# A change to a kernel

A Trainium2 kernel in raw Bass. Each change is traced through the code before it is run; then its result is given, and at the end why.

## The inputs

From the reference program:

~~~python
D_MODEL = 1024
BATCH = 1
SEQ = 256
DEPTH = 2
DEC_BATCH = 8
DEC_SEQ = 1
PAST_LEN = 2048
PAGE_SIZE = 128
N_EVEN = (DEPTH + 1) // 2
N_ODD = DEPTH // 2
MIX_A = D_MODEL // 2
MIX_B = D_MODEL - MIX_A
HG_HEAD_DIM = 128
HG_HEADS = MIX_A // HG_HEAD_DIM
GDN_HEAD_DIM = 128
GDN_HEADS = MIX_B // GDN_HEAD_DIM
GDN_CONV = 4
POOL_WINDOWS = (2, 4, 8, 16)
POOL_GROUPS = len(POOL_WINDOWS)
POOL_GROUP_DIM = D_MODEL // POOL_GROUPS
POOL_BUF = max(POOL_WINDOWS) - 1
D_FF = ((8 * D_MODEL // 3 + 127) // 128) * 128
IN_EVEN = 4 * MIX_A + 4 * MIX_B + 2 * GDN_HEADS
HG_CHUNK = 32
GDN_CHUNK = 64
EPS = 1e-6
kernel_name = 'hybrid_hgrn2_gdn_pool_decoder_step'
~~~

The reference program's inputs, by name, type and shape:

~~~text
x_prompt: float32 [1, 256, 1024]
x_sample: float32 [8, 1, 1024]
state_hgrn: float32 [1, 8, 4, 128, 128]
state_gdn: float32 [1, 8, 4, 128, 128]
state_gdn_conv: float32 [1, 8, 3, 1536]
state_pool: float32 [1, 8, 15, 1024]
hgrn_lb: float32 [1, 512]
w_in_even: float32 [1, 1024, 4104]
hgrn_norm_w: float32 [1, 128]
gdn_conv_w: float32 [1, 4, 1536]
gdn_a_log: float32 [1, 4]
gdn_dt_bias: float32 [1, 4]
gdn_norm_w: float32 [1, 128]
w_out_even: float32 [1, 1024, 1024]
pool_w_in: float32 [1, 1024, 1024]
pool_w_group: float32 [1, 4, 256, 256]
pool_scale: float32 [1, 1024]
norm_ffn1: float32 [2, 1024]
ffn1_w_gate: float32 [2, 1024, 2816]
ffn1_w_up: float32 [2, 1024, 2816]
ffn1_w_down: float32 [2, 2816, 1024]
norm_mix: float32 [2, 1024]
norm_ffn2: float32 [2, 1024]
ffn2_w_gate: float32 [2, 1024, 2816]
ffn2_w_up: float32 [2, 1024, 2816]
ffn2_w_down: float32 [2, 2816, 1024]
final_norm: float32 [1024]
~~~

## The kernel

This version passes the check below. Parts that the changes do not touch are left out, as marked.

~~~python
from contextlib import ExitStack
import numpy as np
import concourse.bass as bass
from concourse import mybir
F32 = mybir.dt.float32
F32R = mybir.dt.float32r
BF16 = mybir.dt.bfloat16
U16 = mybir.dt.uint16
ALU = mybir.AluOpType
ACT = mybir.ActivationFunctionType
P = 128
EPS = 1e-6
PROMPT, NSAMP = 256, 8
TOK = PROMPT + NSAMP
CH = PROMPT // P
D, DFF = 1024, 2816
KD, KF = D // P, DFF // P
BLK = 256
NB = DFF // BLK
HEADS, DH = 4, 128
MIX = D // 2
CONV = 4
CT = 3 * MIX // P
WINDOWS = (2, 4, 8, 16)
PBUF = max(WINDOWS) - 1
PAD = PBUF + 1
LEVELS = 7
# ... lines 28 to 33 stand in the diff
WO = [(0, 0), (1, 0), (0, 1), (1, 1), (2, 0), (2, 1), (3, 0), (3, 1)]
S_FFN = [0, FFN_SLOTS + 40, 2 * FFN_SLOTS + 40, 3 * FFN_SLOTS + 50]
S_PROJ = FFN_SLOTS
S_WOUT = S_PROJ + 32
S_PIN = 3 * FFN_SLOTS + 40
S_PGRP = S_PIN + 8
TOTAL = 4 * FFN_SLOTS + 50
assert S_PGRP + 2 == S_FFN[3] and S_FFN[3] + FFN_SLOTS == TOTAL
C_NORM, C_SCALE, C_CONV, C_HGN, C_GDN, NPAR = 0, 56, 64, 112, 113, 114
def build(nc, A, O_):
    (x_prompt, x_sample, state_hgrn, state_gdn, state_conv, state_pool, w_in, hgn, conv_w, a_log,
     dt_bias, gdn_n, w_out, pool_in, pool_grp, pool_scale, n_ffn1, f1g, f1u, f1d, n_mix, n_ffn2, f2g, f2u,
# ... lines 46 to 51 left out
    with ctx:
# ... lines 53 to 56 left out
        raw = sb("raw", [P, RAW, SLOT])
# ... lines 58 to 60 left out
        hn = sb("hn", [P, KD, TOK])
        rstd = sb("rstd", [P, TOK])
        ident = sb("ident", [P, P])
        mean_w = sb("mean_w", [P, P])
# ... lines 65 to 67 left out
        lvl = sb("lvl", [P, 2 * LEVELS + 1, P], BF16)
        par = sb("par", [P, NPAR])
# ... lines 70 to 74 left out
        with ExitStack() as ffn_space:
            x_hi = sb("x_hi", [P, KD, TOK], F32R, ffn_space)
            x_lo = sb("x_lo", [P, KD, TOK], F32R, ffn_space)
# ... lines 78 to 85 left out
        C = sb("C", [P, CT, TOK])
        O = sb("O", [P, KD, TOK])
        DEC = sb("DEC", [P, 8, P])
        AT = sb("AT", [P, 8, P])
        with ExitStack() as xw_space:
            xw_hi = sb("xw_hi", [P, KD, TOK], F32R, xw_space)
            xw_lo = sb("xw_lo", [P, KD, TOK], F32R, xw_space)
        TU = sb("TU", [P, 16, P])
        T = TU[:, 0:8, :]
        U = TU[:, 8:16, :]
        CROW = TU[:, :, :].rearrange("p i n -> p (i n)")[:, 0:CT * P]
        XVK = sb("XVK", [P, 24, P])
        X = XVK[:, 0:8, :]
        VT = XVK[:, 8:16, :]
# ... lines 100 to 132 left out
        SMALL = sb("SMALL", [P, 400])
# ... lines 134 to 136 left out
        ps = ctx.enter_context(nc.psum_tensor("ps", [P, 8, 512], F32))
        psA = ps[:, 4:6, :].rearrange("p b (i n) -> p (b i) n", n=P)
        psC = ps[:, 0:2, :].rearrange("p b (i n) -> p (b i) n", n=P)
        psD = ps[:, 2:4, :].rearrange("p b (i n) -> p (b i) n", n=P)
        psB = ps[:, 6:8, :].rearrange("p b (i n) -> p (b i) n", n=P)
# ... lines 142 to 152 left out
        def st(name):
            if name not in stage_sem:
                stage_sem[name] = sem(name)
            return stage_sem[name]
        block = ctx.enter_context(nc.Block())
        rstd2 = rstd[:, :].unsqueeze(1).broadcast_to([P, 2, TOK])
        def v(base, i, per):
            return base if i is None else base + i * per
        def samples_stored(eng, bufs=range(6)):
            for r in bufs:
                eng.wait_ge(st(f"samp_out{r}"), 32 if r < 2 else 16)
# ... lines 164 to 170 left out
        def _(sp):
            def load(s, src, i=None):
                if s >= RAW:
                    sp.wait_ge(lo_done, v(s - RAW + 1, i, 8))
                sp.dma_start(raw[:, s % RAW, :], src).then_inc(raw_in[s % RAW], 16)
            def cols(w, half, c0):
                return w[half * 512:(half + 1) * 512, :].rearrange("(k p) n -> p k n", p=P)[:, :, bass.ds(c0, BLK)]
            def load4(s, src, i=None):
                if s >= RAW:
                    sp.wait_ge(lo_done, v(s - RAW + 1, i, 8))
                sp.dma_start(raw[:, s % RAW, :].rearrange("p (k n) -> p k n", k=4), src)\
                    .then_inc(raw_in[s % RAW], 16)
            def ffn(n):
                s0 = S_FFN[n]
                wg, wu, wd = FFN_W[n]
                for q in range(4):
                    load4(s0 + q, cols((wg, wu)[q // 2], q % 2, 0))
                with sp.Fori(0, NB // 2) as i:
                    for q in range(8):
                        c0 = i * (2 * BLK) + (1 + q // 4) * BLK
                        load4(s0 + 4 + q, cols((wg, wu)[q // 2 % 2], q % 2, c0), i)
# ... lines 192 to 198 left out
            for n, b in enumerate(PROJ):
                for half in range(2):
                    load4(S_PROJ + 2 * n + half, cols(w_in[0], half, b * BLK))
            for q, (n, half) in enumerate(WO):
                load4(S_WOUT + q, cols(w_out[0], half, n * BLK))
# ... lines 204 to 212 stand in the diff
            def slots(lo, hi):
                for q in range(lo, hi):
                    tick(S_PROJ + q)
                    if q % 2 == 0 and q > 4:
                        evac(q // 2 - 1)
            def evac(n):
                b = PROJ[n]
                act.wait_ge(used, S_PROJ + 2 * n + 2)
# ... lines 221 to 223 left out
                A.copy(PT[:, 2 * b:2 * b + 2, :], ps[:, z:z + 2, 0:TOK]).then_inc(p_ready, 1)
            def tap0(c0):
                act.wait_ge(p_ready, c0 // 2 + 2 if c0 == 8 else (2 if c0 == 4 else 4))
                for c in range(c0, c0 + 4):
                    w = C_CONV + (CONV - 1) * CT + c
                    ins = A.activation(C[:, c, 0:PROMPT], PT[:, 16 + c, 0:PROMPT], ACT.Identity, scale=par[:, w:w + 1])
# ... lines 230 to 233 left out
            A.copy(CB[:, :, :], ps[:, 6, 0:CT * 24].rearrange("p (c r) -> p c r", c=CT)).then_inc(st("conv_hist"), 1)
# ... lines 235 to 246 left out
            A.activation(C[:, 0:8, :], C[:, 0:8, :], ACT.Silu).then_inc(st("conv_silu"), 1)
            slots(14, 15)
            act.wait_ge(st("conv_silu"), 1)
            A.activation(hn[:, :, :], C[:, 0:8, :], ACT.Square).then_inc(st("norm_sq"), 1)
            slots(15, 16)
            act.wait_ge(st("tok_T"), 1)
            A.copy(SMALL[:, 0:32], ps[:, 6, 0:32]).then_inc(st("gb_tok"), 1)
            act.wait_ge(st("conv"), 2)
            A.activation(C[:, 8:12, :], C[:, 8:12, :], ACT.Silu).then_inc(st("conv_silu"), 1)
            act.wait_ge(st("gb_rows_mm"), 1)
            A.activation(SMALL[:, 96:128], ps[:, 7, 0:32], ACT.Exp)
            A.copy(SMALL[:, 128:160], ps[:, 7, 32:64]).then_inc(st("bs"), 1)
            act.wait_ge(st("brow"), 1)
            A.activation(QE[:, :, :], psA[:, 4:8, :], ACT.Exp)
            A.activation(SMALL[:, 64:72], psA[:, :, P - 1], ACT.Exp).then_inc(st("ebl"), 1)
            slots(16, 18)
            act.wait_ge(st("ncum"), 1)
            A.activation(SMALL[:, 48:56], SMALL[:, 40:48], ACT.Exp, scale=-1.0).then_inc(st("ebt"), 1)
# ... lines 265 to 269 left out
            def decay_state(j):
                act.wait_ge(st(f"samp_in{j if j < 6 else j - 6}"), 16 if j < 6 else 32)
                h = j % 4
                for b in range(NSAMP):
                    col = SMALL[:, 96 + 8 * h + b:97 + 8 * h + b] if j < 4 else GG[:, h, PROMPT + b:PROMPT + b + 1]
# ... lines 275 to 283 left out
            qa, fa = PT[:, 0:4, :], PT[:, 4:8, :]
            qpv = QP.rearrange("p (h t) -> p h t", h=4)
            ksv = KS.rearrange("p (h t) -> p h t", h=4)
            A.activation(GG[:, :, :], fa, ACT.Sigmoid)
# ... lines 288 to 305 stand in the diff
            act.wait_ge(st("hg_in"), 1)
            A.copy(HVT, psC).then_inc(st("hvt"), 1)
            gates = [lambda: A.activation(PT[:, 12:16, :], PT[:, 12:16, :], ACT.Sigmoid),
                     lambda: A.activation(PT[:, 28:32, :], PT[:, 28:32, :], ACT.Silu).then_inc(st("gates"), 1)]
            for l in range(1, LEVELS):
                act.wait_ge(st("inv_x"), l)
                if l == 1:
                    act.wait_ge(st("inv"), 1)
                A.copy(half_cols(Xf, l, 0), half_cols(psAf, l, 0)).then_inc(st("inv_xc"), 1)
                if l <= 2:
                    gates[l - 1]()
                if l == 1:
                    act.wait_ge(st("kv3"), 1)
                    A.copy(KVH[:, 0, :], SMALL[:, 192:224])
                    A.copy(KVH[:, 1, :].rearrange("p (h b) -> p h b", h=4), PT[:, 8:12, PROMPT:TOK])\
# ... lines 321 to 326 left out
                if l < LEVELS - 1:
                    act.wait_ge(st("inv_u"), l)
                    A.copy(U[:, :, :], psC).then_inc(st("inv"), 1)
# ... lines 330 to 332 left out
            A.copy(HKT, psC).then_inc(st("hkt"), 1)
            act.wait_ge(st("hs1_mm"), 1)
            A.copy(HS1, ps[:, 2, :]).then_inc(st("hs1"), 1)
            act.wait_ge(st("s1_mm"), 1)
            A.copy(S1[:, :, :], psA[:, 0:4, :]).then_inc(st("s1"), 1)
            act.wait_ge(st("ho_mm"), 1)
            samples_stored(act, (2, 3))
            A.copy(O[:, 0:4, 0:PROMPT], psC.rearrange("p (h c) t -> p h (c t)", h=4)).then_inc(st("o_a"), 1)
# ... lines 341 to 343 left out
            A.activation(hn[:, 0:4, :], O[:, 0:4, :], ACT.Square).then_inc(st("norm_sq"), 1)
# ... lines 345 to 348 left out
            A.copy(O[:, 4:8, 0:P], psA[:, 0:4, :])
            A.copy(O[:, 4:8, P:2 * P], psA[:, 4:8, :]).then_inc(st("o_b"), 1)
            act.wait_ge(st("o_b"), 1)
            A.activation(hn[:, 4:8, :], O[:, 4:8, :], ACT.Square).then_inc(st("norm_sq"), 1)
            act.wait_ge(st("norm_ss"), 3)
            A.activation(RN2[:, :], ps[0:4, 6, 0:TOK], ACT.Sqrt, bias=eps[0:4, 0:1]).then_inc(st("norm_root"), 1)
            samples_stored(act, (4, 5))
            for k in range(KD):
                if k % 4 == 0:
                    act.wait_ge(st("o_norm"), 2 * (k // 4) + 2)
                A.copy(x_hi[:, k, :], O[:, k, :]).then_inc(st("o_hi"), 1)
            for q in range(8):
                tick(S_WOUT + q)
                if q in (3, 4):
                    norm(2, range(2 * q - 6, 2 * q - 4))
            norm(2, range(4, 8))
# ... lines 365 to 377 stand in the diff
            norm(5)
        @block.scalar
        def _(act):
            chain = [0]
            def link(ins):
                chain[0] += 1
                ins.then_inc(act_chain, 1)
                act.wait_ge(act_chain, chain[0])
            def tick(s, i=None):
                w = s + LEAD
                if w >= TOTAL:
                    return
                if w >= SPL:
# ... lines 391 to 405 stand in the diff
            def root(n):
                act.wait_ge(ss_done, n + 1)
                nc.scalar.activation(rstd[:, :], ps[:, SSB, 0:TOK], ACT.Sqrt, bias=eps[:, 0:1]).then_inc(root_done, 1)
# ... lines 409 to 414 left out
            def ffn(n):
# ... lines 416 to 421 left out
                def round_a(b, i=None):
                    act.wait_ge(prod_done, v(b + 1, i, 2))
                    f = 2 * (b - b0) if i is None else i * 4 + 2 * (b - b0)
                    nc.scalar.copy(a_hi[:, bass.ds(f, 2), :], pr[:, :, :]).then_inc(ahi_done, 1)
# ... lines 426 to 453 left out
            nc.scalar.copy(par[:, :], ps[:, 0, 0:NPAR]).then_inc(st("par_ok"), 1)
# ... lines 455 to 467 left out
            for c in range(3):
                act.wait_ge(st("y_T"), c + 1)
                n = P if c < CH else NSAMP
                src = ps[0:n, (0, 2, 4)[c]:(0, 2, 4)[c] + 2, :]
                nc.scalar.copy(PTf[0:n, c * D:(c + 1) * D].rearrange("p (a b) -> p a b", a=2), src)\
                    .then_inc(st("y_ok"), 1)
        def even_vector(dve, tick, link, residual, weighted, normed):
            V = nc.vector
            def slots(lo, hi):
                for q in range(lo, hi):
                    tick(S_PROJ + q)
            def conv(c0, n):
                dve.wait_ge(st("tap0"), n)
                for j in range(CONV - 2, -1, -1):
                    back = CONV - 1 - j
# ... lines 483 to 490 left out
            def evac(n):
                dve.wait_ge(used, S_PROJ + 2 * n + 2)
# ... lines 493 to 515 left out
            V.tensor_scalar(GB[:, 0, :], GB[:, 7, :], ab8[:, 0:1], None, ALU.add).then_inc(st("gb_u"), 1)
# ... lines 517 to 532 left out
            tmp = SMALL[:, 256:256 + CT * NSAMP].rearrange("p (c b) -> p c b", c=CT)
# ... lines 534 to 553 left out
            V.tensor_scalar(SMALL[:, 40:48], ps[:, 6, 32:40], -1.0, None, ALU.mult).then_inc(st("ncum"), 1)
# ... lines 555 to 568 left out
            link(V.tensor_tensor(DEC[:, :, :], DEC[:, :, :], upper[:, :].unsqueeze(1).broadcast_to([P, 8, P]),
                                 ALU.mult))
            for y, t0 in ((0, 4), (1, 0)):
                dve.wait_ge(st("norm_bc"), y + 1)
                V.tensor_tensor(C[:, t0:t0 + 4, :], C[:, t0:t0 + 4, :], ps[:, 4:8, 0:TOK], ALU.mult)\
# ... lines 574 to 577 left out
            for i in range(8):
                ins = V.scalar_tensor_tensor(AT[:, i, :], psA[:, i, :], SMALL[:, 72 + i:73 + i], AT[:, i, :],
                                             ALU.mult, ALU.mult)
            ins.then_inc(st("at"), 1)
            slots(24, 25)
            dve.wait_ge(st("kq_mm"), 1)
            V.tensor_tensor(DEC[:, :, :], DEC[:, :, :], psB, ALU.mult).then_inc(st("aqk"), 1)
            slots(25, 26)
# ... lines 586 to 617 stand in the diff
                    dve.wait_ge(st("kv_T"), 1)
                hi = KVH[:, :, :].bitcast(F32)
                k3, v3 = KV3[:, 0], KV3[:, 1]
                V.tensor_copy(k3[:, 0:2, :], hi[:, 0, :].unsqueeze(1).broadcast_to([P, 2, 32]))
                V.tensor_copy(v3[:, 0:3:2, :], hi[:, 1, :].unsqueeze(1).broadcast_to([P, 2, 32]))
                V.tensor_tensor(hb(k3[:, 2, :]), keys, hb(hi[:, 0, :]), ALU.subtract)
                V.tensor_tensor(hb(v3[:, 1, :]), values, hb(hi[:, 1, :]), ALU.subtract).then_inc(st("kv3"), 1)
            def kv_rows(y):
                dve.wait_ge(st("kv_T"), y + 1)
                if y:
                    dve.wait_ge(st("samp_outer"), 4)
                V.tensor_tensor(KM[:, :, :], ps[0:96, 7, 256:384].unsqueeze(1).broadcast_to([96, HEADS, P]),
                                headm[:, :].unsqueeze(2).broadcast_to([96, HEADS, P]), ALU.mult)
# ... lines 631 to 637 stand in the diff
            V.tensor_scalar(QP, QP, DH ** -0.5, None, ALU.mult).then_inc(st("hg_q"), 1)
# ... lines 639 to 644 stand in the diff
                half = 1 << l
                n = 1024 // (2 * half)
                off = sum(1024 >> (m + 1) for m in range(l))
# ... lines 648 to 654 left out
                else:
                    tv = tots[-1].rearrange("p (j two) -> p j two", two=2)
                    left, right, nxt = tv[:, :, 0], tv[:, :, 1], TOTS[:, off:off + n]
                    q4 = QP.rearrange("p (j two r) -> p j two r", two=2, r=half)[:, :, 1, :]
                    k4 = KS.rearrange("p (j two r) -> p j two r", two=2, r=half)[:, :, 0, :]
                    lb = left.unsqueeze(2).broadcast_to([P, n, half])
# ... lines 661 to 665 left out
            dve.wait_ge(used, S_PROJ + 32)
# ... lines 667 to 674 left out
            def new_state(j):
                dve.wait_ge(st("samp_dec"), j + 1)
                dve.wait_ge(st("samp_outer"), j + 1)
                V.tensor_tensor(SV(j), SV(j), psD, ALU.add).then_inc(st("samp_new"), 1)
            kv_rows(0)
            for r in range(LEVELS + 1):
                dve.wait_ge(st("hg_att"), r + 1)
                if r == 0:
                    dve.wait_ge(st("hg_merge"), 1)
                    V.copy_predicated(ATT[:, :, :], mask(2 * LEVELS), psC).then_inc(st("hg_merge"), 1)
# ... lines 685 to 691 left out
                if 1 <= r < LEVELS - 1:
                    dve.wait_ge(st("inv_t"), r)
                    merge(T, LEVELS + r, r, 0, psAf).then_inc(st("inv_tc"), 1)
                elif r == LEVELS - 1:
                    dve.wait_ge(st("inv_u"), r)
                    dve.wait_ge(st("inv"), r)
                    merge(U, r, r, 1, psAf).then_inc(st("inv"), 1)
# ... lines 699 to 711 left out
            dve.wait_ge(st("samp_read"), 8)
            V.tensor_tensor(WV[:, 2, :], ps[:, 7, 128:160], vn, ALU.mult)
            link(V.tensor_tensor(hb(WV[:, 4, :]), hb(ps[:, 7, 160:192]), PT[:, 8:12, smp], ALU.mult))
            V.tensor_tensor(O[:, 4:8, smp], rd[:, :, :, 0], hb(WV[:, 2, :]), ALU.add).then_inc(st("so"), 1)
            V.tensor_tensor(O[:, 0:4, smp], hb(ps[:, 7, 0:32]), hb(WV[:, 4, :]), ALU.add).then_inc(st("so"), 1)
# ... lines 717 to 719 left out
            dve.wait_ge(st("hg_lvl"), LEVELS + 1)
            link(V.tensor_tensor(hs2v, hs1v, totc, ALU.mult))
            dve.wait_ge(st("hs2_mm"), 1)
            V.tensor_tensor(HS2, HS2, ps[:, 3, :], ALU.add).then_inc(st("hs2"), 1)
# ... lines 724 to 727 left out
            V.tensor_tensor(VT[:, 4:8, :], VT[:, 4:8, :], VN[:, 4:8, :], ALU.subtract).then_inc(st("rhs1"), 1)
# ... lines 729 to 753 left out
            V.tensor_tensor(S2[:, :, :], S2[:, :, :], psB[:, 4:8, :], ALU.add).then_inc(st("s2"), 1)
# ... lines 755 to 757 left out
            for q in range(8):
                tick(S_WOUT + q)
                if q in (3, 4, 6):
                    residual(1.0, out_ended, None, {3: range(0, 2), 4: range(2, 4), 6: range(4, 6)}[q])
                if q in (4, 6):
                    for d in range(q - 4, q - 2):
                        weighted(2, d)
            residual(1.0, out_ended, None, range(6, 8))
            for d in range(4, 8):
                weighted(2, d)
        def odd_vector(dve, tick, link, residual, root_inverse):
            V = nc.vector
            W = PAD + TOK
            up = PTf[:, 0:KD * W].rearrange("p (k t) -> p k t", k=KD)
            wa = PTf[:, KD * W:2 * KD * W].rearrange("p (k t) -> p k t", k=KD)
            wb = PTf[:, 2 * KD * W:3 * KD * W].rearrange("p (k t) -> p k t", k=KD)
            cnt = SMALL[:, 0:64].rearrange("p (g t) -> p g t", g=4)
# ... lines 775 to 825 stand in the diff
            def link(ins):
                chain[0] += 1
                ins.then_inc(dve_chain, 1)
                dve.wait_ge(dve_chain, chain[0])
            def tick(s, i=None):
                w = s + LEAD
                if w >= TOTAL:
                    return
                dve.wait_ge(hi_done, v(w + 1, i, 8))
                nc.vector.tensor_tensor(w_lo[:, w % SPL, :], raw[:, w % RAW, :],
                                        w_hi[:, w % SPL, :].bitcast(F32), ALU.subtract).then_inc(lo_done, 1)
            def lo_h(k):
                dve.wait_ge(xhi_done, k + 1)
# ... lines 839 to 855 stand in the diff
            def root_inverse(n):
                dve.wait_ge(root_done, n + 1)
                nc.vector.reciprocal(rstd[:, :], rstd[:, :]).then_inc(rstd_done, 1)
                dve.wait_ge(rstd_done, n + 1)
            def normed(n, s=None):
                root_inverse(n)
                for k in range(KD):
                    nc.vector.scalar_tensor_tensor(hn[:, k, :], x[:, k, :], par[:, 8 * n + k:8 * n + k + 1],
# ... lines 864 to 868 left out
                if n < 6:
                    lo_h(KD - 1)
                    tick(s + 1)
            def ffn(n):
                s0, b0 = S_FFN[n], NB * n
                def gate(b, i=None):
                    dve.wait_ge(used, v(s0 + 4 * (b - b0) + 2, i, 8))
# ... lines 876 to 880 left out
                def factor(b, i=None):
                    dve.wait_ge(silu_done, v(b + 1, i, 2))
                    nc.vector.tensor_tensor(sg[:, :, :], sg[:, :, :], rstd2, ALU.mult).then_inc(sg_done, 1)
                def prod(b, i=None):
                    dve.wait_ge(sg_done, v(b + 1, i, 2))
                    dve.wait_ge(used, v(s0 + 4 * (b - b0) + 4, i, 8))
# ... lines 887 to 931 left out
            for d in range(KD):
                nc.vector.tensor_copy(x[:, d, :], ps[:, d, 0:TOK]).then_inc(x_done, 1)
# ... lines 934 to 947 left out
        def even_tensor(pe, mm, three, blk_slot, first_slot, xw_slot, norm):
            tr = nc.tensor.transpose
# ... lines 950 to 952 left out
            pe.wait_ge(root_done, 2)
            for q in range(2):
                xw_slot(S_PROJ + 2 + q, q, 0)
            def slots(lo, hi):
                for q in range(lo, hi):
                    n = q // 2
                    if n >= 2 and q % 2 == 0:
                        pe.wait_ge(p_ready, n - 1)
                    blk_slot(S_PROJ + q, q % 2, 2 * ((n + 1) % 2), None, nwait if n == 2 else None)
# ... lines 962 to 986 left out
            ins.then_inc(st("tok_T"), 1)
# ... lines 988 to 990 left out
            ins.then_inc(st("gb_rows_mm"), 1)
# ... lines 992 to 1010 left out
            for y, t0 in ((0, 4), (1, 0)):
                if y:
                    pe.wait_ge(st("qk_n"), 1)
                for h in range(4):
                    ins = mm(ps[:, 4 + h, 0:TOK], ident[0:8, t0 + h:t0 + h + 1].broadcast_to([8, P]), RN[:, 0:TOK],
# ... lines 1016 to 1019 left out
            for i, (c, h) in enumerate(ch):
                kk = C[:, 4 + h, c * P:(c + 1) * P]
                ins = mm(psA[:, i, :], kk, kk, start=True, stop=True)
            ins.then_inc(st("kk_mm"), 1)
            for i, (c, h) in enumerate(ch):
                ins = mm(psB[:, i, :], C[:, 4 + h, c * P:(c + 1) * P], C[:, h, c * P:(c + 1) * P], start=True,
# ... lines 1026 to 1042 stand in the diff
                    .then_inc(st("samp_kq_mm"), 1)
            def kv_rows(y):
                pe.wait_ge(st("kv3"), y + 1)
                if y:
                    pe.wait_ge(st("kv_rows"), 1)
                for z in range(2):
# ... lines 1049 to 1063 stand in the diff
                ins = tr(psC[:, i, :], PT[:, 8 + h, c * P:(c + 1) * P], ident[:, :])
            ins.then_inc(st("hvt_T"), 1)
            for r in range(LEVELS + 1):
                inverse = 1 <= r < LEVELS
                if inverse:
                    pe.wait_ge(st("inv_tc"), r)
                    for i in range(8):
                        ins = mm(psA[:, i, :], AT[:, i, :], T[:, i, :], start=True, stop=True)
# ... lines 1072 to 1075 left out
                else:
                    pe.wait_ge(st("hg_lvl"), r)
                    pe.wait_ge(st("hg_merge"), r + 1)
                    if r >= 2:
                        pe.wait_ge(st("inv"), min(r, LEVELS - 1))
# ... lines 1081 to 1083 left out
                if inverse:
                    pe.wait_ge(st("inv_xc"), r)
                    pe.wait_ge(st("inv"), r)
# ... lines 1087 to 1089 left out
                    ins.then_inc(st("inv_t" if r < LEVELS - 1 else "inv_u"), 1)
# ... lines 1091 to 1094 left out
                if r >= 4:
# ... lines 1096 to 1099 left out
                    ins.then_inc(st("samp_read"), 1)
# ... lines 1101 to 1106 left out
                if 1 <= r < LEVELS - 1:
                    pe.wait_ge(st("inv_tc"), r + 1)
# ... lines 1109 to 1112 left out
            pe.wait_ge(st("inv"), LEVELS)
# ... lines 1114 to 1116 left out
            pe.wait_ge(st("hg_lvl"), LEVELS + 1)
            pe.wait_ge(st("hg_merge"), LEVELS + 2)
# ... lines 1119 to 1179 left out
            for q, (n, half) in enumerate(WO):
# ... lines 1181 to 1186 left out
                for k4 in range(4):
                    k = 4 * half + k4
                    pe.wait_ge(st("o_lo"), k + 1)
                    for j in range(2):
                        ins = three(ps[:, 2 * n + j, 0:TOK], s, k4 * BLK + j * P, x_hi[:, k, :], x_lo[:, k, :],
                                    k == 0, k == KD - 1)
                ins.then_inc(used, 1)
            norm(2)
        def odd_tensor(pe, mm, three, first_slot, xw_slot, norm):
            tr = nc.tensor.transpose
# ... lines 1197 to 1232 stand in the diff
            mm = nc.tensor.matmul
            def three(out, s, c0, hi, lo, first, last):
                wh = w_hi[:, s % SPL, c0:c0 + P]
                wl = w_lo[:, s % SPL, c0:c0 + P]
                mm(out, wh, hi, start=first, stop=False)
                mm(out, wh, lo, start=False, stop=False)
                return mm(out, wl, hi, start=False, stop=last)
            def blk_slot(s, half, banks, i=None, k_wait=None, hi=x_hi, lo=x_lo):
                pe.wait_ge(lo_done, v(s + 1, i, 8))
                for k4 in range(4):
                    k = 4 * half + k4
                    if k_wait:
                        pe.wait_ge(*k_wait(k))
                    for j in range(2):
                        ins = three(ps[:, banks + j, 0:TOK], s, k4 * BLK + j * P, hi[:, k, :], lo[:, k, :],
                                    k == 0, k == KD - 1)
# ... lines 1249 to 1265 stand in the diff
                s0, b0, nn = S_FFN[n], NB * n, FFN_NORM[n]
                def blk(b, i=None):
                    s = s0 + 4 * (b - b0)
                    banks = 4 * ((b - b0 + 1) % 2)
                    for q in range(4):
# ... lines 1271 to 1274 left out
                        if b == b0 and q == 0:
                            first_slot(s, banks, nn)
                        else:
                            if b == b0 and q == 2:
                                pe.wait_ge(x_done, 8 * nn + 8)
                            xw_slot(s + q, q % 2, banks + 2 * (q // 2), nn if b == b0 and q == 1 else None, i)
                blk(b0)
                pe.wait_ge(root_done, nn + 1)
# ... lines 1283 to 1286 left out
                def down(f, ds, i=None):
                    hi, lo = (a_hi[:, f, :], a_lo[:, f, :]) if i is None else \
# ... lines 1289 to 1297 left out
                down(0, range(4, 8)).then_inc(used, 1)
                down(1, range(4, 8)).then_inc(used, 1)
                with pe.Fori(0, 2) as i:
                    for f in range(2, 10):
                        pe.wait_ge(lo_done, v(s1 + f + 1, i, 8))
                        down(f, range(8), i).then_inc(used, 1)
                for f in range(18, KF - 2):
                    pe.wait_ge(lo_done, s1 + f + 1)
                    down(f, range(8)).then_inc(used, 1)
                pe.wait_ge(lo_done, s1 + KF)
                pe.wait_ge(alo_done, b0 + NB)
                for d in range(KD):
                    ins = down(KF - 2, [d])
                    if d == KD - 1:
                        ins.then_inc(used, 1)
# ... lines 1313 to 1316 left out
            nc.tensor.transpose(ps[:, 0, 0:NPAR], X[0:NPAR, 0, :], ident[0:NPAR, 0:NPAR]).then_inc(x_T, 1)
# ... lines 1318 to 1343 left out
        def _(pool):
            G = nc.gpsimd
            n_chain = [0]
            def link(ins):
                n_chain[0] += 1
                ins.then_inc(pool_chain, 1)
                pool.wait_ge(pool_chain, n_chain[0])
            prow = X[:, 0, :]
            rows = [(n_ffn1[0], 0), (n_mix[0], 1), (n_ffn2[0], 2), (n_ffn1[1], 3), (n_mix[1], 4), (n_ffn2[1], 5),
                    (n_fin, 6), (pool_scale[0], 7)]
            for src, r in rows:
                pool.dma_start(prow[8 * r:8 * r + 8, :], src.rearrange("(k p) -> k p", p=P)).then_inc(par_in, 16)
            pool.dma_start(prow[C_CONV:C_HGN, :], conv_w[0].rearrange("j (c p) -> (j c) p", p=P)).then_inc(par_in, 16)
            pool.dma_start(prow[C_HGN:C_HGN + 1, :], hgn).then_inc(par_in, 16)
            pool.dma_start(prow[C_GDN:C_GDN + 1, :], gdn_n).then_inc(par_in, 16)
# ... lines 1359 to 1400 left out
            def store(dst, src):
                outs[0] += 16
                pool.dma_start(dst, src).then_inc(st("stored"), 16)
            store(conv_s[0, :, 0:CONV - 2, :], state_conv[0, :, 1:CONV - 1, :])
            store(pool_s[0, :, 0:PBUF - 1, :], state_pool[0, :, 1:PBUF, :])
            pool.wait_ge(x_done, 8 * 2)
# ... lines 1407 to 1414 left out
            def load_state(j):
                src = (state_gdn if j < 4 else state_hgrn)[0, :, j % 4]
                pool.dma_start(SV(j), src.rearrange("b k v -> k b v")).then_inc(st(f"samp_in{j if j < 6 else j - 6}"), 16)
# ... lines 1418 to 1423 left out
            pool.dma_start(conv_p[0, 0], CROW[0:3, :]).then_inc(st("conv_rows_out"), 16)
            pool.dma_start(conv_s[0, :, CONV - 2, :], CROW[3:11, :]).then_inc(st("conv_rows_out"), 16)
            pool.wait_ge(used, S_PROJ + 32)
            load_state(4)
            load_state(5)
            for j in range(8):
                pool.wait_ge(st("samp_new"), j + 1)
                dst = (gdn_s if j < 4 else hg_s)[0, :, j % 4]
                pool.dma_start(dst.rearrange("b k v -> k b v"), SV(j)).then_inc(st(f"samp_out{j if j < 6 else j - 6}"), 16)
                if 1 <= j <= 2:
                    pool.wait_ge(st(f"samp_out{j - 1}"), 16)
                    load_state(j + 5)
            pool.wait_ge(st("hs2"), 1)
            pool.dma_start(hg_p[0, 0].rearrange("h k v -> k h v"), HS2.rearrange("p (h n) -> p h n", h=4))\
# ... lines 1438 to 1444 stand in the diff
            prows = C[:, 0:4, 0:256]
            store(pool_p[0, 0].rearrange("t (a n) -> t a n", a=4), prows[0:PBUF])
            store(pool_s[0, :, PBUF - 1, :].rearrange("t (a n) -> t a n", a=4), prows[PBUF:PBUF + NSAMP])
# ... lines 1448 to 1459 left out
_OUTS = [(1, PROMPT, D), (NSAMP, 1, D), (1, 1, HEADS, DH, DH), (1, 1, HEADS, DH, DH), (1, 1, CONV - 1, 3 * MIX),
# ... lines 1461 to 1466 left out
    arrays, ins, outs = {}, [], []
# ... lines 1468 to 1476 left out
~~~

## The check

Each version is built for the chip and then run in the instruction-level simulator with its race detector on. The run must end, and the outputs must be finite and agree with the reference within bounds. A version can fail by a data race, a semaphore race, a deadlock, NaN or inf, wrong values, a read of memory that it has not written, or a refusal by the build. The simulator fills memory that was never written with NaN and refuses most reads of bytes that still belong to an earlier tile. The race detector takes semaphore waits and drains, with what follows from them, as order. Queue order serves between TensorE's matmuls and transposes, except in the row-tile case below; on another engine it does not order a compute instruction's write after an earlier compute instruction's read, whatever the distance. It also counts as data races, when nothing orders them, two engines on one PSUM bank and 32-partition quadrant, reads included; two matmuls from different row tiles of one tiling mode into one bank and quadrant; and two Pool instructions in which different Q7 cores both read or both write the same 16 partitions, the cores being counted from each operand's start partition. A wait on an engine's compute instruction covers its earlier compute instructions. Most reads of SBUF or PSUM bytes last written under another tensor's name are refused, padding included.

## Change 1, to the kernel above

~~~diff
--- before.py
+++ after.py
@@ -28,6 +28,8 @@
 SLOT = 1024
 RAW, SPL = 4, 4
 LEAD = SPL - 1
+GROUPS = (3, 2, 1, 0)
+ORDER5 = (4, 5, 6, 7, 2, 3, 0, 1)
 SSB = 0
 FFN_SLOTS = NB * 4 + KF
 PROJ = [10, 11, 8, 9, 12, 13, 2, 3, 0, 1, 4, 5, 6, 7, 14, 15]
@@ -204,9 +206,9 @@
             ffn(1)
             ffn(2)
             for q in range(8):
-                load4(S_PIN + q, cols(pool_in[0], q % 2, q // 2 * BLK))
+                load4(S_PIN + q, cols(pool_in[0], q % 2, (3 - q // 2) * BLK))
             for q in range(2):
-                load4(S_PGRP + q, pool_grp[0, 2 * q:2 * q + 2].rearrange("g (k p) n -> p (g k) n", p=P))
+                load4(S_PGRP + q, pool_grp[0, 2 - 2 * q:4 - 2 * q].rearrange("g (k p) n -> p (g k) n", p=P))
             ffn(3)
         def even_scalar(act, tick, link, norm, normed):
             A = nc.scalar
@@ -288,18 +290,17 @@
             A.activation(ksv, fa[:, :, 0:PROMPT], ACT.Sigmoid, scale=-1.0)
             A.activation(SMALL[:, 192:224].rearrange("p (h b) -> p h b", h=4), fa[:, :, PROMPT:TOK],
                          ACT.Sigmoid, scale=-1.0)
-            slots(26, 28)
+            slots(26, 27)
+            act.wait_ge(st("vt_T"), 1)
+            A.copy(VT[:, :, :], psB).then_inc(st("vt"), 1)
+            slots(27, 28)
             A.activation(qpv, qa[:, :, 0:PROMPT], ACT.Silu)
             A.activation(SMALL[:, 224:256].rearrange("p (h b) -> p h b", h=4), qa[:, :, PROMPT:TOK],
                          ACT.Silu).then_inc(st("hg_in"), 1)
-            slots(28, 29)
-            act.wait_ge(st("vt_T"), 1)
-            A.copy(VT[:, :, :], psB).then_inc(st("vt"), 1)
-            slots(29, 31)
+            slots(28, 32)
             act.wait_ge(st("samp_vn"), 1)
             A.copy(KVH[:, 0, :].rearrange("p (h b) -> p h b", h=4), C[:, 4:8, PROMPT:TOK])
             A.copy(KVH[:, 1, :], WV[:, 0, :]).then_inc(st("kv_hi"), 1)
-            slots(31, 32)
             evac(15)
             act.wait_ge(p_ready, 16)
             act.wait_ge(st("hvt_T"), 1)
@@ -365,13 +366,16 @@
         def odd_scalar(act, tick, norm, root):
             tick(S_PIN)
             root(4)
-            for q in range(1, 8):
+            for q in range(1, 4):
                 tick(S_PIN + q)
-            for k in range(KD):
-                act.wait_ge(st("pool_d"), k + 1)
-                nc.scalar.copy(x_hi[:, k, :], hn[:, k, :]).then_inc(st("pool_hi"), 1)
+            for m, gi in enumerate(GROUPS):
+                act.wait_ge(st("pool_d"), m + 1)
+                nc.scalar.copy(x_hi[:, 2 * gi:2 * gi + 2, :], hn[:, 2 * gi:2 * gi + 2, :]).then_inc(st("pool_hi"), 1)
+                if m < 3:
+                    tick(S_PIN + 2 * m + 4)
+                    tick(S_PIN + 2 * m + 5)
             act.wait_ge(st("prow_T"), 1)
-            nc.scalar.copy(C[0:23, 0:4, 0:256], ps[0:23, 4:6, :].rearrange("p b (i n) -> p (b i) n", n=256))\
+            nc.scalar.copy(C[0:23, 0:4, 0:256], ps[0:23, 2:4, :].rearrange("p b (i n) -> p (b i) n", n=256))\
                 .then_inc(st("prow"), 1)
             tick(S_PGRP)
             tick(S_PGRP + 1)
@@ -391,15 +395,16 @@
                     act.wait_ge(used, v(w - SPL + 1, i, 8))
                 act.wait_ge(raw_in[w % RAW], v(16 * (w // RAW + 1), i, 16 * 8 // RAW))
                 nc.scalar.copy(w_hi[:, w % SPL, :], raw[:, w % RAW, :]).then_inc(hi_done, 1)
-            def square(n, d):
-                act.wait_ge(x_done, 8 * n + d + 1)
+            def square(n, z, d):
+                act.wait_ge(x_done, 8 * n + z + 1)
                 nc.scalar.activation(hn[:, d, :], x[:, d, :], ACT.Square).then_inc(sq_done, 1)
             def round_h(k):
                 act.wait_ge(hn_done, k + 1)
                 nc.scalar.copy(x_hi[:, k, :], hn[:, k, :]).then_inc(xhi_done, 1)
             def norm(n, tiles=range(KD)):
-                for d in tiles:
-                    square(n, d)
+                for z in tiles:
+                    d = ORDER5[z] if n == 5 else z
+                    square(n, z, d)
                     if n < 6:
                         nc.scalar.activation(xw_hi[:, d, :], x[:, d, :], ACT.Identity,
                                              scale=par[:, 8 * n + d:8 * n + d + 1]).then_inc(xwhi_done, 1)
@@ -586,32 +591,12 @@
             dve.wait_ge(st("ebl"), 1)
             dve.wait_ge(st("qk_n"), 2)
             V.tensor_tensor(QE[:, :, :], QE[:, :, :], C[:, 0:4, P:2 * P], ALU.mult).then_inc(st("qe"), 1)
-            idb = ident[:, :].unsqueeze(1).broadcast_to([P, 8, P])
-            def mask(m):
-                return lvl[:, m, :].bitcast(U16).unsqueeze(1).broadcast_to([P, 8, P])
-            dve.wait_ge(st("conv_rows_out"), 32)
-            V.tensor_copy(T[:, :, :], idb)
-            slots(26, 27)
-            link(V.tensor_copy(U[:, :, :], idb))
-            slots(27, 28)
-            dve.wait_ge(st("at"), 1)
-            V.copy_predicated(U[:, :, :], mask(0), AT[:, :, :])
-            slots(28, 29)
-            dve.wait_ge(st("a_T"), 1)
-            V.copy_predicated(T[:, :, :], mask(LEVELS), psA).then_inc(st("inv_tc"), 1)
-            dve.wait_ge(st("tok_T"), 1)
-            dve.wait_ge(st("gb_rows_mm"), 1)
-            V.memset(X[:, :, :], 0.0).then_inc(st("inv"), 1)
-            slots(29, 30)
             smp = slice(PROMPT, TOK)
             def hb(ap):
                 return ap.rearrange("p (h b) -> p h b", h=4)
             vn, kq, tmp2 = WV[:, 0, :], WV[:, 1, :], WV[:, 2, :]
             V.tensor_tensor(hb(kq), C[:, 4:8, smp], C[:, 0:4, smp], ALU.mult).then_inc(st("samp_kq"), 1)
-            dve.wait_ge(st("samp_read"), 4)
             rd = ps[:, 7, 32:96].rearrange("p (h b y) -> p h b y", h=4, y=2)
-            link(V.tensor_tensor(hb(tmp2), C[:, 8:12, smp], rd[:, :, :, 1], ALU.subtract))
-            V.tensor_tensor(vn, tmp2, SMALL[:, 128:160], ALU.mult).then_inc(st("samp_vn"), 1)
             def kv_parts(y, keys, values):
                 dve.wait_ge(st("kv_hi"), y + 1)
                 if y:
@@ -631,7 +616,23 @@
                 V.tensor_tensor(VM[:, :, :], ps[0:96, 7, 384:512].unsqueeze(1).broadcast_to([96, NSAMP, P]),
                                 diagm[:, :].unsqueeze(2).broadcast_to([96, NSAMP, P]), ALU.mult)\
                     .then_inc(st("kv_rows"), 1)
-            kv_parts(0, C[:, 4:8, smp], hb(vn))
+            idb = ident[:, :].unsqueeze(1).broadcast_to([P, 8, P])
+            def mask(m):
+                return lvl[:, m, :].bitcast(U16).unsqueeze(1).broadcast_to([P, 8, P])
+            dve.wait_ge(st("conv_rows_out"), 32)
+            V.tensor_copy(T[:, :, :], idb)
+            slots(26, 27)
+            link(V.tensor_copy(U[:, :, :], idb))
+            slots(27, 28)
+            dve.wait_ge(st("at"), 1)
+            V.copy_predicated(U[:, :, :], mask(0), AT[:, :, :])
+            slots(28, 29)
+            dve.wait_ge(st("a_T"), 1)
+            V.copy_predicated(T[:, :, :], mask(LEVELS), psA).then_inc(st("inv_tc"), 1)
+            dve.wait_ge(st("tok_T"), 1)
+            dve.wait_ge(st("gb_rows_mm"), 1)
+            V.memset(X[:, :, :], 0.0).then_inc(st("inv"), 1)
+            slots(29, 30)
             dve.wait_ge(st("hg_in"), 1)
             link(V.tensor_scalar(SMALL[:, 224:256], SMALL[:, 224:256], DH ** -0.5, None, ALU.mult))
             V.tensor_tensor(WV[:, 3, :], SMALL[:, 192:224], SMALL[:, 224:256], ALU.mult).then_inc(st("samp_kq"), 1)
@@ -639,6 +640,10 @@
             slots(30, 31)
             V.memset(ATT[:, :, :], 0.0).then_inc(st("hg_merge"), 1)
             slots(31, 32)
+            dve.wait_ge(st("samp_read"), 4)
+            link(V.tensor_tensor(hb(tmp2), C[:, 8:12, smp], rd[:, :, :, 1], ALU.subtract))
+            V.tensor_tensor(vn, tmp2, SMALL[:, 128:160], ALU.mult).then_inc(st("samp_vn"), 1)
+            kv_parts(0, C[:, 4:8, smp], hb(vn))
             g = GG[:, :, 0:PROMPT]
             tots = []
             def level_update(l):
@@ -775,51 +780,61 @@
             dve.wait_ge(x_done, 8 * 5)
             tick(S_PIN)
             root_inverse(4)
-            V.memset(up[:, :, 0:PAD], 0.0)
+            link(V.memset(up[:, :, 0:PAD], 0.0))
             for gi, w in enumerate(WINDOWS):
                 link(V.memset(cnt[:, gi, :], 1.0 / w))
                 for t in range(w - 1):
                     ins = V.memset(cnt[:, gi, t:t + 1], 1.0 / (t + 1))
                 link(ins)
-            for q in range(1, 8):
-                tick(S_PIN + q)
-                if q % 2:
-                    dve.wait_ge(used, S_PIN + q + 1)
-                    z = (q + 1) % 8
-                    V.tensor_tensor(up[:, q - 1:q + 1, PAD:], ps[:, z:z + 2, 0:TOK], rstd2, ALU.mult)\
-                        .then_inc(st("pool_u"), 1)
-            dve.wait_ge(st("pool_u"), 4)
-            src, dst = up, wa
+            tick(S_PIN + 1)
+            dve.wait_ge(st("pool_hist"), 1)
+            V.tensor_copy(SMALL[:, 64:128], ps[:, 1, 0:64]).then_inc(st("hist_sums"), 1)
             end = PAD + PROMPT
-            for gi, w in enumerate(WINDOWS):
-                lo, back = w - 1, w // 2
-                link(V.tensor_tensor(dst[:, 2 * gi:, lo:end], src[:, 2 * gi:, lo:end],
-                                     src[:, 2 * gi:, lo - back:end - back], ALU.add))
-                win = dst[:, 2 * gi:2 * gi + 2, PAD:PAD + PROMPT]
-                u = up[:, 2 * gi:2 * gi + 2, PAD:PAD + PROMPT]
-                out = hn[:, 2 * gi:2 * gi + 2, :]
+            def rest(m):
+                gi = GROUPS[m]
+                dve.wait_ge(st("pool_hi"), m + 1)
+                V.tensor_tensor(x_lo[:, 2 * gi:2 * gi + 2, :], hn[:, 2 * gi:2 * gi + 2, :],
+                                x_hi[:, 2 * gi:2 * gi + 2, :].bitcast(F32), ALU.subtract).then_inc(st("pool_lo"), 1)
+            for m, gi in enumerate(GROUPS):
+                pair, w = slice(2 * gi, 2 * gi + 2), WINDOWS[gi]
+                dve.wait_ge(used, S_PIN + 2 * m + 2)
+                z = (2 * m + 2) % 8
+                V.tensor_tensor(up[:, pair, PAD:], ps[:, z:z + 2, 0:TOK], rstd2, ALU.mult).then_inc(st("pool_u"), 1)
+                dve.wait_ge(st("pool_u"), m + 1)
+                if m < 3:
+                    tick(S_PIN + 2 * m + 2)
+                src, dst = up, wa
+                for step in range(gi + 1):
+                    back = 1 << step
+                    lo = 2 * back - 1
+                    link(V.tensor_tensor(dst[:, pair, lo:end], src[:, pair, lo:end], src[:, pair, lo - back:end - back],
+                                         ALU.add))
+                    src, dst = dst, (wb if dst is wa else wa)
+                win = src[:, pair, PAD:PAD + PROMPT]
+                u = up[:, pair, PAD:PAD + PROMPT]
+                out = hn[:, pair, :]
                 V.scalar_tensor_tensor(out[:, :, 16:PROMPT], win[:, :, 16:], 1.0 / w, u[:, :, 16:], ALU.mult,
                                        ALU.subtract)
-                link(V.tensor_tensor(out[:, :, 0:16], win[:, :, 0:16],
-                                     cnt[:, gi, :].unsqueeze(1).broadcast_to([P, 2, 16]), ALU.mult))
+                us = up[:, pair, PAD + PROMPT:]
+                hs = SMALL[:, 64 + 16 * gi:80 + 16 * gi].rearrange("p (k b) -> p k b", k=2)
+                V.tensor_tensor(out[:, :, 0:16], win[:, :, 0:16],
+                                cnt[:, gi, :].unsqueeze(1).broadcast_to([P, 2, 16]), ALU.mult)
+                dve.wait_ge(st("hist_sums"), 1)
+                link(V.tensor_tensor(hs, hs, us, ALU.add))
                 V.tensor_tensor(out[:, :, 0:16], out[:, :, 0:16], u[:, :, 0:16], ALU.subtract)
-                if gi == 0:
-                    dve.wait_ge(st("pool_hist"), 1)
-                us = up[:, 2 * gi:2 * gi + 2, PAD + PROMPT:]
-                hs = ps[:, 1, 16 * gi:16 * gi + 16].rearrange("p (k b) -> p k b", k=2)
-                tmp = SMALL[:, 64 + 16 * gi:80 + 16 * gi].rearrange("p (k b) -> p k b", k=2)
-                link(V.tensor_tensor(tmp, hs, us, ALU.add))
-                V.scalar_tensor_tensor(out[:, :, PROMPT:TOK], tmp, 1.0 / w, us, ALU.mult, ALU.subtract)\
-                    .then_inc(st("pool_d"), 2)
-                src, dst = dst, (wb if dst is wa else wa)
-            dve.wait_ge(st("pool_d"), 8)
-            for k in range(KD):
-                dve.wait_ge(st("pool_hi"), k + 1)
-                V.tensor_tensor(x_lo[:, k, :], hn[:, k, :], x_hi[:, k, :].bitcast(F32), ALU.subtract)\
-                    .then_inc(st("pool_lo"), 1)
+                V.scalar_tensor_tensor(out[:, :, PROMPT:TOK], hs, 1.0 / w, us, ALU.mult, ALU.subtract)\
+                    .then_inc(st("pool_d"), 1)
+                if m < 3:
+                    tick(S_PIN + 2 * m + 3)
+                if m == 2:
+                    tick(S_PIN + 6)
+                    tick(S_PIN + 7)
+                if m:
+                    rest(m - 1)
+            rest(3)
             tick(S_PGRP)
             tick(S_PGRP + 1)
-            residual(par[:, C_SCALE:C_SCALE + 8], lambda d: (used, S_PGRP + d // 4 + 1), 5)
+            residual(par[:, C_SCALE:C_SCALE + 8], lambda d: (used, S_PGRP + (1 if d >= 4 else 2)), 5)
         @block.vector
         def _(dve):
             chain = [0]
@@ -839,17 +854,19 @@
                 nc.vector.tensor_tensor(x_lo[:, k, :], hn[:, k, :], x_hi[:, k, :].bitcast(F32), ALU.subtract)\
                     .then_inc(xlo_done, 1)
             def residual(scale, ended, n=None, tiles=range(KD)):
-                for d in tiles:
+                order = ORDER5 if n == 5 else range(KD)
+                for z, d in enumerate(tiles if n != 5 else order):
                     dve.wait_ge(*ended(d))
                     sc = scale if isinstance(scale, float) else scale[:, d:d + 1]
                     nc.vector.scalar_tensor_tensor(x[:, d, :], ps[:, d, 0:TOK], sc, x[:, d, :], ALU.mult, ALU.add)\
                         .then_inc(x_done, 1)
-                    if n is not None and n < 6 and d:
-                        weighted(n, d - 1)
+                    if n is not None and n < 6 and z:
+                        weighted(n, z - 1)
                 if n is not None and n < 6:
                     weighted(n, KD - 1)
-            def weighted(n, d):
-                dve.wait_ge(xwhi_done, 8 * n + d + 1)
+            def weighted(n, z):
+                dve.wait_ge(xwhi_done, 8 * n + z + 1)
+                d = ORDER5[z] if n == 5 else z
                 nc.vector.scalar_tensor_tensor(xw_lo[:, d, :], x[:, d, :], par[:, 8 * n + d:8 * n + d + 1],
                                                xw_hi[:, d, :].bitcast(F32), ALU.mult, ALU.subtract)\
                     .then_inc(xwlo_done, 1)
@@ -1026,17 +1043,16 @@
                          stop=True)
             ins.then_inc(st("kq_mm"), 1)
             slots(22, 26)
-            pe.wait_ge(st("at"), 1)
-            for i in range(8):
-                ins = tr(psA[:, i, :], AT[:, i, :], ident[:, :])
-            ins.then_inc(st("a_T"), 1)
-            slots(26, 28)
             pe.wait_ge(st("aqk"), 1)
             pe.wait_ge(st("conv_silu"), 2)
             for i, (c, h) in enumerate(ch):
                 ins = tr(psB[:, i, :], C[:, 8 + h, c * P:(c + 1) * P], ident[:, :])
             ins.then_inc(st("vt_T"), 1)
-            slots(28, 30)
+            slots(26, 27)
+            pe.wait_ge(st("at"), 1)
+            for i in range(8):
+                ins = tr(psA[:, i, :], AT[:, i, :], ident[:, :])
+            ins.then_inc(st("a_T"), 1)
             def key_query(y):
                 pe.wait_ge(st("samp_kq"), y + 1)
                 mm(ps[:, 7, 128 + 32 * y:160 + 32 * y], ones[:, :], WV[:, 1 + 2 * y, :], start=True, stop=True)\
@@ -1049,15 +1065,16 @@
                     ins = tr(ps[0:96, 7, 256 + 128 * z:384 + 128 * z], KV3[:, z].rearrange("p a b -> p (a b)"),
                              ident[:, :])
                 ins.then_inc(st("kv_T"), 1)
+            slots(27, 28)
             pe.wait_ge(st("vt"), 1)
             key_query(0)
             for h in range(4):
+                slots(28 + h, 29 + h)
                 pe.wait_ge(st("samp_dec"), h + 1)
                 for b in range(NSAMP):
                     ins = mm(ps[:, 7, 32 + 16 * h + 2 * b:34 + 16 * h + 2 * b], SV(h)[:, b, :],
                              C[:, h:h + 5:4, PROMPT + b], start=True, stop=True)
                 ins.then_inc(st("samp_read"), 1)
-            slots(30, 32)
             kv_rows(0)
             pe.wait_ge(p_ready, 16)
             for i, (h, c) in enumerate(hc):
@@ -1197,36 +1214,37 @@
             W = PAD + TOK
             up = PTf[:, 0:KD * W].rearrange("p (k t) -> p k t", k=KD)
             first_slot(S_PIN, 2, 4)
-            for q in range(1, 8):
-                banks = (2 * (q // 2) + 2) % 8
-                if banks == SSB and q % 2 == 0:
-                    pe.wait_ge(root_done, 5)
-                elif q % 2 == 0:
-                    pe.wait_ge(x_done, 8 * 4 + banks + 2)
-                xw_slot(S_PIN + q, q % 2, banks, 4 if q == 1 else None)
-            pe.wait_ge(st("pool_u"), 4)
             pe.wait_ge(st("pbuf_in"), 16)
             pe.wait_ge(st("consts"), 3)
             for d in range(KD):
                 ins = mm(ps[:, 1, 8 * d:8 * d + 8], PBUFR[0:120, d * P:(d + 1) * P], SEL[0:120, d // 2, :],
                          start=True, stop=True)
             ins.then_inc(st("pool_hist"), 1)
+            for q in range(1, 8):
+                banks = (2 * (q // 2) + 2) % 8
+                if banks == SSB and q % 2 == 0:
+                    pe.wait_ge(root_done, 5)
+                    pe.wait_ge(st("hist_sums"), 1)
+                elif q % 2 == 0:
+                    pe.wait_ge(x_done, 8 * 4 + banks + 2)
+                xw_slot(S_PIN + q, q % 2, banks, 4 if q == 1 else None)
+            pe.wait_ge(st("pool_u"), 4)
             for d in range(KD):
-                ins = tr(ps[0:23, 4 + d // 4, d % 4 * P:(d % 4 + 1) * P], up[:, d, PAD + PROMPT - PBUF:PAD + TOK],
+                ins = tr(ps[0:23, 2 + d // 4, d % 4 * P:(d % 4 + 1) * P], up[:, d, PAD + PROMPT - PBUF:PAD + TOK],
                          ident[:, :])
             ins.then_inc(st("prow_T"), 1)
-            pe.wait_ge(st("pool_d"), 8)
-            pe.wait_ge(st("prow"), 1)
-            for q in range(2):
+            for m, g in enumerate(GROUPS):
+                q = m // 2
                 pe.wait_ge(lo_done, S_PGRP + q + 1)
-                for g2 in range(2):
-                    g = 2 * q + g2
-                    for j in range(2):
-                        for kk in range(2):
-                            pe.wait_ge(st("pool_lo"), 2 * g + kk + 1)
-                            ins = three(ps[:, 2 * g + j, 0:TOK], S_PGRP + q, (2 * g2 + kk) * BLK + j * P,
-                                        x_hi[:, 2 * g + kk, :], x_lo[:, 2 * g + kk, :], kk == 0, kk == 1)
-                ins.then_inc(used, 1)
+                pe.wait_ge(st("pool_lo"), m + 1)
+                if m == 2:
+                    pe.wait_ge(st("prow"), 1)
+                for j in range(2):
+                    for kk in range(2):
+                        ins = three(ps[:, 2 * g + j, 0:TOK], S_PGRP + q, (2 * (g % 2) + kk) * BLK + j * P,
+                                    x_hi[:, 2 * g + kk, :], x_lo[:, 2 * g + kk, :], kk == 0, kk == 1)
+                if m % 2:
+                    ins.then_inc(used, 1)
             norm(5)
         @block.tensor
         def _(pe):
@@ -1249,17 +1267,21 @@
                 ins.then_inc(used, 1)
                 return ins
             def xw_slot(s, half, banks, n=None, i=None):
-                blk_slot(s, half, banks, i, n is not None and (lambda k: (xwlo_done, 8 * n + k + 1)), xw_hi, xw_lo)
+                blk_slot(s, half, banks, i, n is not None and
+                         (lambda k: (xwlo_done, 8 * n + (ORDER5.index(k) if n == 5 else k) + 1)), xw_hi, xw_lo)
             def norm(n, tiles=range(4), frees_slot=False):
-                for d in tiles:
-                    pe.wait_ge(sq_done, 8 * n + d + 1)
-                    ins = mm(ps[:, SSB, 0:TOK], mean_w[:, :], hn[:, d, :], start=d == 0, stop=d == KD - 1)
-                    if d == 0 and frees_slot:
+                for z in tiles:
+                    d = ORDER5[z] if n == 5 else z
+                    pe.wait_ge(sq_done, 8 * n + z + 1)
+                    if n == 5 and z == 0:
+                        pe.wait_ge(x_done, 8 * n + ORDER5.index(SSB) + 1)
+                    ins = mm(ps[:, SSB, 0:TOK], mean_w[:, :], hn[:, d, :], start=z == 0, stop=z == KD - 1)
+                    if z == 0 and frees_slot:
                         ins.then_inc(used, 1)
-                    if d == KD - 1:
+                    if z == KD - 1:
                         ins.then_inc(ss_done, 1)
             def first_slot(s, banks, n):
-                pe.wait_ge(x_done, 8 * n + banks + 2)
+                pe.wait_ge(x_done, 8 * n + (8 if n == 5 else banks + 2))
                 xw_slot(s, 0, banks, n)
                 norm(n, range(4, KD))
             def ffn(n):
@@ -1438,7 +1460,7 @@
                 .then_inc(st("hs2_out"), 16)
             pool.wait_ge(st("s2"), 1)
             store(gdn_p[0, 0].rearrange("h k v -> k h v"), S2[:, :, :])
-            pool.wait_ge(x_done, 8 * 5)
+            samples_stored(pool, (0, 1))
             pool.dma_start(PBUFR[0:NSAMP * PBUF, 0:D], state_pool[0].rearrange("b r n -> (b r) n"))\
                 .then_inc(st("pbuf_in"), 16)
             pool.wait_ge(st("prow"), 1)
~~~

### Trace

1. Inventory, in the diff's order.
- Constants: `GROUPS = (3, 2, 1, 0)` and `ORDER5`.
- SP: `pool_in` column blocks and the `pool_grp` halves load in reverse.
- even_scalar: the `VT` copy from `psB` moves to after `slots(26, 27)`; `slots(28, 32)` now stands before the `samp_vn` wait.
- odd_scalar: ticks split into 0..3, then two per group; `x_hi` is written by pairs; `prow` is read from banks 2 and 3.
- `square`, `norm`, `residual`, `weighted`: index z counts, d is the tile.
- even_vector: the sample read and `kv_parts(0)` move after `slots(31, 32)`; the T/U/X setup moves down.
- odd_vector: a per-group pipeline over `up`, `wa`, `wb`, `hn`, `x_lo`, `SMALL[:, 64:128]`; new semaphore `hist_sums`; ticks interleaved.
- even_tensor: the `C` value transposes go ahead of the `AT` transposes; slots 28..31 are spread over the heads.
- odd_tensor: the history matmuls to bank 1 move up; row transposes go to banks 2 and 3; groups run in `GROUPS` order.
- tensor helpers: `ORDER5` in waits. Pool: `x_done` 40 is replaced by `samples_stored(pool, (0, 1))`.

2. Does the reversed load match its readers? PE slot pair m holds `pool_in` columns of block 3-m, in banks 2, 4, 6, 0 for m = 0..3. DVE reads `z = (2 * m + 2) % 8`, giving 2, 4, 6, 0, into `up[:, pair]` with gi = 3, 2, 1, 0. `pool_grp` slot 0 holds groups 2 and 3; m = 0 takes g = 3 with `g % 2` = 1, and m = 1 takes g = 2 with 0. Both sides agree.

3. Can the even part stall? PE reaches `vt_T` after slot 25 and `aqk`; DVE raises `aqk` after tick 24. ACT then passes `vt_T` after tick 26, writes `VT`, and ticks 27. PE slot 26 needs `lo_done` S_PROJ+27, which DVE tick 23 gives. `a_T` comes after slot 26; DVE waits on it after tick 28, and its tick 28 needs ACT's tick 28, which needs `used` S_PROJ+28. PE has slots 26 and 27 before any `vt` wait, and passes `at`. ACT tick 31 needs `used` S_PROJ+31, which is slot 30, executed at h = 2 after `samp_dec` 2. The `decay_state` calls lie in unprinted lines. `p_ready` at q = 30 is 14, met by `evac(13)` at ACT q = 28. No cycle shows.

4. Is bank 7 free when `key_query(0)` writes it? `psB` spans banks 6 and 7, and the `VT` copy is its last reader; `pe.wait_ge(st("vt"), 1)` stands in front. Closed.

5. Bank 1 in the odd layer: `first_slot` ends with `norm(4, range(4, 8))`, waiting on `sq_done` 40, which follows `x_done` 40, so the residual's read of bank 1 is complete. The `SMALL` copy raises `hist_sums`, and q = 6 (bank 0, and bank 1 with it) waits for it. `PBUFR`'s placement is left out; nothing is concluded from it.

6. `ORDER5` = (4, 5, 6, 7, 2, 3, 0, 1): bank 0 is read by the residual at z = 6, and the norm matmul at z = 0 waits `x_done` 8*5+7. That is after the read of bank 0. `first_slot` with n = 5 waits 48. Counts agree.

7. Now the ticks. `tick(s)` handles w = s+3, and its effect depends on s alone. On DVE the raw slice is `raw[:, w % RAW, :]`, and it increments `lo_done`. Each s may be ticked once, because SP reuses a raw slot on `sp.wait_ge(lo_done, v(s - RAW + 1, i, 8))`. DVE run by hand, offsets from S_PIN:
- before the loop: 0, 1;
- m = 0: `tick(S_PIN + 2 * m + 2)` gives 2, `tick(S_PIN + 2 * m + 3)` gives 3;
- m = 1: 4, 5;
- m = 2: 6, 7, and then `if m == 2:` `tick(S_PIN + 6)`, `tick(S_PIN + 7)`, so 6 and 7 again;
- after: 8, 9.
That is twelve ticks for ten slots. The removed code had 0, 1..7, 8, 9: ten.

8. Does a guard make the second pass a no-op? `if w >= TOTAL: return` does not fire: S_PIN+9 is far below TOTAL. Everything else in the body is emitted.

9. Is the second pass ordered against the load that reuses its raw slot? First tick 6: w = S_PIN+9, reads `raw[(S_PIN+9) % 4]`, and raises `lo_done` to S_PIN+10. SP's load of s = S_PIN+13 goes to the same raw slot and waits `lo_done` >= S_PIN+10, exactly this value. So that DMA is released by the first tick 6. The repeated tick 6 waits only `hi_done` >= S_PIN+10, already true, and reads the same raw slot. Nothing orders this read with the DMA write: SP does not wait for it, and DVE does not wait on `raw_in`. The pair is unordered on every schedule.

10. Further damage from the inflated count: after the repeats `lo_done` is S_PIN+13, though w = S_PIN+11 and S_PIN+12 have no low part yet. The load of S_PIN+15 waits for S_PIN+12 and may overwrite the raw slot of S_PIN+11 while ACT's tick 8 reads it. It can also be in flight with the load of S_PIN+11 on one `raw_in` semaphore, whose increments the Trainium skill's DMA page says may mix. That is a later semaphore fault.

11. ACT's ticks: 0..3, m = 0 gives 4, 5; m = 1 gives 6, 7; m = 2 gives `2 * m + 4` = 8 and 9, which are S_PGRP and S_PGRP+1. The lines after `prow` tick S_PGRP and S_PGRP+1 again. These copies rewrite `w_hi` slots and push `hi_done` two too high, so FFN 3 would use wrong slots.

12. Could a deadlock come earlier? ACT tick 9 in m = 2 waits `used` S_PGRP+1, which PE gives after group m = 1. That needs `pool_lo` 2 (DVE `rest(1)`, in m = 2), `pool_u` 4 (DVE m = 3 start), `lo_done` S_PIN+9 (tick 5) and slot 7. DVE m = 3 needs `used` S_PIN+8 only. `pool_hi` 3 precedes ACT's tick 8. No cycle stands here, so the repeated ticks are reached.

13. Weighing: the even-layer moves and the bank changes close on their waits. The repeated DVE ticks 6 and 7 against SP's loads of S_PIN+13 and S_PIN+14 are certain and come first; the mixed `raw_in` increments and wrong weights follow. The forecast is a data race on `raw`, with a semaphore race or wrong values as lesser alternatives.

Verdict before the run: it fails with a data race (chance of passing: 4 in 100).

### Result

The version failed with a data race.

~~~text
RaceCondition: Single-core race (core 0)
READ(raw) without proper synchronization with prior op WRITE(raw) that updates raw_in3 to 1008, but this READ only waited on raw_in3 >= 992. The prior op is SDMA packets on HWDGE queue of SP (qSPDynamicHW) engines 0,1,2,3,4,5,6,7,8,9,10,11,12,13,14,15 (#251 on engine 0).
Prior Instruction I-681 :  SP DMACopy wait:S[lo_done]>=248 out=[dt.float32@raw_set+3072:[[4096, 128], [256, 4], [1, 256]]] in=[dt.float32@in_ffn2_w_up_set+4325376:[[2816, 128], [360448, 4], [1, 256]]] queue=qSPDynamicHW mode=Copy oob_is_err=True cce_op=AluOpType.bypass single_packet=False ant_dge_precooked=True  update:S[raw_in3]+=16
Current Instruction I-3423 : DVE TensorTensor wait:S[hi_done]>=248 out=[dt.float32r@w_lo_set+3072:[[4096, 128], [1, 1024]]] in=[dt.float32@raw_set+3072:[[4096, 128], [1, 1024]], dt.float32@w_hi_set+3072:[[4096, 128], [1, 1024]]] op=AluOpType.subtract  update:S[lo_done]++1
~~~

## Trying a fix

Step 9 found this: SP's wait `lo_done` >= 248 loads slot 251 (`raw_in3` 1008); DVE's `hi_done` >= 248 read is repeated tick 244 (`raw_in3` 992). Each tick must run once: drop DVE's second 6 and 7, and, for step 11, end ACT's loop ticks at 7.

~~~diff
--- before.py
+++ after.py
@@ -372,5 +372,5 @@
                 act.wait_ge(st("pool_d"), m + 1)
                 nc.scalar.copy(x_hi[:, 2 * gi:2 * gi + 2, :], hn[:, 2 * gi:2 * gi + 2, :]).then_inc(st("pool_hi"), 1)
-                if m < 3:
+                if m < 2:
                     tick(S_PIN + 2 * m + 4)
                     tick(S_PIN + 2 * m + 5)
@@ -827,7 +827,4 @@
                 if m < 3:
                     tick(S_PIN + 2 * m + 3)
-                if m == 2:
-                    tick(S_PIN + 6)
-                    tick(S_PIN + 7)
                 if m:
                     rest(m - 1)
~~~

DVE and ACT now each run offsets 0 to 9 once, so `lo_done` and `hi_done` enter FFN 3 at the right counts. DVE ticks 6 and 7 need ACT's, which follow `pool_d` 2 and need slots up to 6; those need only DVE ticks up to 3, so no cycle appears. ACT ticks 8 and 9 follow `prow`. The early `PBUFR` load and the `ORDER5` waits in FFN 3 remain the risk, since the race could have hidden a fault there. Chance of passing: 85 in 100.

The patched version passed the check.

The pass confirms that with each tick run once the race on `raw` is gone. No run tested the DVE or the ACT hunk alone, and the patched version was not run on a chip. It cures the fault without an added wait. It gives up only the change's place for ACT's ticks 8 and 9, inside the group loop at m = 2; they stay after the `prow` copy. `PBUFR` and `ORDER5`, which the forecast left as risks, passed.

## Why change 1 failed

The message names an unordered pair: a read of a buffer must be ordered after the DMA that writes it, for example by a wait on that DMA's semaphore or one that follows from it, or the DMA must be ordered after the read. Here neither holds for the repeated read; the Trainium skill's DMA page adds that only the full completion count shows landed data. Before the change each DVE tick ran once, so its increment of `lo_done` freed a raw slot that no later tick read before waiting for the new load. A chip would be exposed too (not run): the second pass can subtract old `w_hi` from new `raw` bytes into `w_lo`, and the extra `lo_done` counts release later loads and matmuls early.

The trace in hindsight. The forecast was right. Steps 7 and 9 decided it: the tick count and the released load hold.

Step 1 is false in "two per group": `if m < 3` gives two in three of the four groups, as step 11 counts. Step 11 is false in "FFN 3 would use wrong slots": `w % SPL` keeps the slot numbers; the repeats disturb contents and counts.

Step 3 leaves the `decay_state` calls open, being unprinted, and step 5 the place of `PBUFR`. The patched version's pass clears both for the check. ACT's repeated ticks 8 and 9 and the inflated `lo_done` of step 10 are both absent from the patched version; the failing run reported neither.

To carry over. When slot-preparing calls are redistributed over an unrolled loop, list each engine's calls with their slot numbers and require each slot exactly once. A repeated call can read a buffer already released for reloading, and it inflates the count that later work waits on.
